# Two two-layer blocks mixing attention, convolution, recurrence and feed-forward, 512 tokens

A Trainium2 kernel in Tile, and a series of changes to it. Each change is traced through the code, then its result is given.

The kernel keeps activations transposed, eight `x` tiles of 128 features by 512 tokens, and walks two layers of a first block and two of a second. Each weight piece, except the block-diagonal ones in `bdt`, is loaded from HBM into `raw` and split into high and low `F32R` parts, and `mm3` sums three matmuls per term in PSUM; ScalarE and VectorE evacuate the banks, with GpSimd adding squares. Attention is written as Python generators, and `Side.beside` traces other projections, convolutions, the recurrence and the gates between their yields. Tiles come from tagged slots (`work`, `gate`, `hl`, `pad`, `hc` and eight PSUM banks); a tile takes a slot at its first write and frees it after its last access. All cross-engine ordering is generated from those tile accesses.

## The inputs

The reference program's inputs, by name, type and shape:

~~~text
x: float32 [1, 512, 1024]
norm_g: float32 [2, 1024]
w_in: float32 [2, 1024, 3584]
w_out: float32 [2, 1024, 1024]
conv_a_w: float32 [2, 31, 256]
conv_a_b: float32 [2, 256]
ln_a_g: float32 [2, 256]
ln_a_b: float32 [2, 256]
conv_b_w: float32 [2, 3, 256]
swa_sink: float32 [2, 4]
na_rpb: float32 [2, 4, 15, 31]
final_norm_g: float32 [1024]
g_mix_2: float32 [2, 1024]
w_in_2: float32 [2, 1024, 4256]
w_pool_grp_2: float32 [2, 4, 64, 64]
pool_scale_2: float32 [2, 256]
w_pool_proj_2: float32 [2, 256, 1024]
g_q_2: float32 [2, 384]
w_q_up_2: float32 [2, 384, 768]
g_kv_2: float32 [2, 256]
w_kv_up_2: float32 [2, 256, 1024]
w_mla_o_2: float32 [2, 512, 1024]
conv_w_2: float32 [2, 4, 256]
conv_b_2: float32 [2, 256]
w_lru_a_2: float32 [2, 4, 64, 64]
b_lru_a_2: float32 [2, 256]
w_lru_x_2: float32 [2, 4, 64, 64]
b_lru_x_2: float32 [2, 256]
lru_lambda_2: float32 [2, 256]
w_lru_proj_2: float32 [2, 256, 1024]
b_gate_2: float32 [2, 3072]
w_out_2: float32 [2, 1024, 1024]
g_ffn_2: float32 [2, 1024]
w_ff1_2: float32 [2, 1024, 4096]
w_ff2_2: float32 [2, 4096, 1024]
g_final_2: float32 [1024]
~~~

## The kernel

This version passes the check below.

~~~python
from contextlib import ExitStack
import numpy as np
import concourse.bass as bass
import concourse.tile as tile
from concourse import mybir
from concourse._compat import with_exitstack
F32 = mybir.dt.float32
F32R = mybir.dt.float32r
I32 = mybir.dt.int32
AF = mybir.ActivationFunctionType
ALU = mybir.AluOpType
AX = mybir.AxisListType
PSUM = bass.MemoryType.PSUM
P = 128
S = 512
D = 1024
KD = D // P
DEPTH = 2
EPS = 1e-6
NEG = -1e30
FLOOR = -3.0e38
CH = 1024
WORK = 11
PROBS = 2
RAW, WBUF = 2, 2
AU, AV, AZ, BB, BC, BX, BZ, CQ, CK, CV, CZ, DQ, DK, DV, DZ = 0, 2, 4, 6, 8, 10, 12, 14, 16, 17, 18, 20, 22, 24, 26
SWA_ORDER = (0, 2, 1, 3)
_VECS = [
    ("norm_g", DEPTH, D), ("conv_a_b", DEPTH, 256), ("ln_a_g", DEPTH, 256), ("ln_a_b", DEPTH, 256),
    ("final_norm_g", 1, D), ("g_mix_2", DEPTH, D), ("pool_scale_2", DEPTH, 256), ("g_q_2", DEPTH, 384),
    ("g_kv_2", DEPTH, 256), ("conv_b_2", DEPTH, 256), ("b_lru_a_2", DEPTH, 256), ("b_lru_x_2", DEPTH, 256),
    ("lru_lambda_2", DEPTH, 256), ("b_gate_2", DEPTH, 3072), ("g_ffn_2", DEPTH, D), ("g_final_2", 1, D),
]
_CONVS = [("conv_a_w", DEPTH, 31), ("conv_b_w", DEPTH, 3), ("conv_w_2", DEPTH, 4)]
HEADED = ("w_pool_grp_2", "w_lru_a_2", "w_lru_x_2")
VCOL = {}
_n = 0
for _name, _l, _w in _VECS:
    VCOL[_name] = (_n, _w // P)
    _n += _l * _w // P
for _name, _l, _w in _CONVS:
    VCOL[_name] = (_n, 2 * _w)
    _n += _l * 2 * _w
NVEC = _n
@with_exitstack
def two_blocks(ctx: ExitStack, tc: tile.TileContext, g: dict):
    nc = tc.nc
    V, A, G, T = nc.vector, nc.scalar, nc.gpsimd, nc.tensor
    cst = ctx.enter_context(tc.tile_pool(name="cst", bufs=1))
    wp = ctx.enter_context(tc.tile_pool(name="wp", bufs=1))
    ap_ = ctx.enter_context(tc.tile_pool(name="act", bufs=1))
    ps = ctx.enter_context(tc.tile_pool(name="ps", bufs=1, space=PSUM))
    cnt = [0]
    def uniq(n):
        cnt[0] += 1
        return f"{n}_{cnt[0]}"
    def work(n="w", shape=(P, S), dt=F32):
        return ap_.tile(list(shape), dt, tag="work", name=uniq(n), bufs=WORK)
    def gate(n="g", shape=(P, S), dt=F32):
        return ap_.tile(list(shape), dt, tag="gate", name=uniq(n), bufs=16)
    def hl(n="hl", dt=F32R):
        return ap_.tile([P, S], dt, tag="hl", name=uniq(n), bufs=32)
    def small(n="s", dt=F32):
        return ap_.tile([P, 8], dt, tag="small", name=uniq(n), bufs=24)
    def mmps(n="mm"):
        return ps.tile([P, S], F32, tag="mm", name=uniq(n), bufs=3)
    def auxps(n="aux"):
        return ps.tile([P, S], F32, tag="aux", name=uniq(n), bufs=1)
    def scps(n="sc"):
        return ps.tile([P, S], F32, tag="sc", name=uniq(n), bufs=2)
    def tps(n="t"):
        return ps.tile([P, S], F32, tag="t", name=uniq(n), bufs=1)
    def ops(n="o"):
        return ps.tile([P, S], F32, tag="o", name=uniq(n), bufs=1)
    x = [ap_.tile([P, S], F32, tag=f"x{k}", name=f"x{k}", bufs=1) for k in range(KD)]
    vec = cst.tile([P, NVEC], F32, name="vec")
    nc.sync.dma_start(out=vec, in_=g["vec"])
    nc.sync.dma_start(out=x[0], in_=g["xT"][0:P, :])
    def col(name, l, c):
        o, w = VCOL[name]
        o += l * w + c
        return vec[:, o : o + 1]
    def const(name, shape):
        t = cst.tile(list(shape), F32, name="c_" + name)
        nc.sync.dma_start(out=t, in_=g[name])
        return t
    ones = cst.tile([P, P], F32, name="ones")
    G.memset(ones, 1.0)
    mean256 = cst.tile([P, P], F32, name="mean256")
    G.memset(mean256, 1.0 / 256)
    ident_r = cst.tile([P, P], F32R, name="ident_r")
    def split(src, hi, lo, scale=None, n=None):
        if scale is None:
            A.activation(hi, src, AF.Copy)
            V.tensor_tensor(lo, src, hi.bitcast(F32), op=ALU.subtract)
        else:
            A.activation(hi, src, AF.Copy, scale=scale)
            V.scalar_tensor_tensor(lo, src, scale, hi.bitcast(F32), op0=ALU.mult, op1=ALU.subtract)
    def split_tile(src, scale=None, n="h"):
        hi, lo = hl(n + "h"), hl(n + "l")
        split(src, hi, lo, scale)
        return hi, lo
    def weights(dram, kk, m):
        n = kk * m
        raw = wp.tile([P, CH], F32, tag="raw", name=uniq("raw"), bufs=RAW)
        nc.sync.dma_start(out=raw[:, :n], in_=dram)
        hi = wp.tile([P, CH], F32R, tag="whi", name=uniq("whi"), bufs=WBUF)
        lo = wp.tile([P, CH], F32R, tag="wlo", name=uniq("wlo"), bufs=WBUF)
        split(raw[:, :n], hi[:, :n], lo[:, :n])
        h = hi[:, :n].rearrange("p (k m) -> p k m", k=kk)
        l = lo[:, :n].rearrange("p (k m) -> p k m", k=kk)
        return h, l
    def mm3(out, terms):
        n = len(terms)
        for i, ((wh, wl), (xh, xl)) in enumerate(terms):
            T.matmul(out, lhsT=wh, rhs=xh, start=(i == 0), stop=False)
            T.matmul(out, lhsT=wh, rhs=xl, start=False, stop=False)
            T.matmul(out, lhsT=wl, rhs=xh, start=False, stop=(i == n - 1))
    def gemm(dram, xs, out=None, w=None):
        kk = len(xs)
        h, l = w or weights(dram, kk, P)
        out = mmps() if out is None else out
        mm3(out, [((h[:, k, :], l[:, k, :]), xs[k]) for k in range(kk)])
        return out
    def token_sums(parts, blocks=4):
        p = auxps("ss")
        for i, t in enumerate(parts):
            T.matmul(p[:, : blocks * P], lhsT=ones, rhs=t[:, : blocks * P], start=(i == 0), stop=(i == len(parts) - 1))
        ss, junk = small("ss"), work("pick")
        for b in range(blocks):
            V.tensor_tensor_reduce(out=junk[:, b * P : (b + 1) * P], in0=p[:, b * P : (b + 1) * P], in1=ident, scale=1.0,
                                   scalar=0.0, op0=ALU.mult, op1=ALU.add, accum_out=ss[:, b : b + 1])
        return ss[:, :blocks]
    def mean_eps(ss, n):
        v = small("v")[:, : ss.shape[1]]
        V.tensor_scalar(v, ss, 1.0 / n, EPS, op0=ALU.mult, op1=ALU.add)
        return v
    def rsqrt(v):
        y, t = small("y")[:, : v.shape[1]], small("t")[:, : v.shape[1]]
        V.tensor_scalar(y.bitcast(I32), v.bitcast(I32), 1, None, op0=ALU.arith_shift_right)
        V.tensor_scalar(y.bitcast(I32), y.bitcast(I32), -1.0, float(0x5F3759DF), op0=ALU.mult, op1=ALU.add)
        for _ in range(3):
            V.tensor_tensor(t, y, y, op=ALU.mult)
            V.scalar_tensor_tensor(t, t, -0.5, v, op0=ALU.mult, op1=ALU.mult)
            V.scalar_tensor_tensor(y, t, 1.5, y, op0=ALU.add, op1=ALU.mult)
        return y
    def spread(y, n="rstd"):
        blocks = y.shape[1]
        yh, yl = small("yh", dt=F32R)[:, :blocks], small("yl", dt=F32R)[:, :blocks]
        V.tensor_copy(yh, y)
        V.tensor_tensor(yl, y, yh.bitcast(F32), op=ALU.subtract)
        p = auxps("sp")
        for b in range(blocks):
            o = p[:, b * P : (b + 1) * P]
            T.matmul(o, lhsT=yh[:, b : b + 1].to_broadcast([P, P]), rhs=ident_r, start=True, stop=False)
            T.matmul(o, lhsT=yl[:, b : b + 1].to_broadcast([P, P]), rhs=ident_r, start=False, stop=True)
        r = ap_.tile([P, S], F32, tag="rstd", name=uniq(n), bufs=3)
        A.activation(r[:, : blocks * P], p[:, : blocks * P], AF.Copy)
        return r
    def rstd_of(parts, n, blocks=4):
        return spread(rsqrt(mean_eps(token_sums(parts, blocks), n)))
    class SumSq:
        def __init__(self, eng=G):
            self.acc, self.last, self.eng = None, None, eng
        def add(self, src, scale=1.0):
            sq = work("sq")[:, : src.shape[1]]
            A.activation(sq, src, AF.Square, scale=scale)
            if self.last is not None:
                if self.acc is None:
                    self.acc = self.last
                else:
                    new = work("sqa")[:, : src.shape[1]]
                    self.eng.tensor_tensor(new, self.acc, self.last, op=ALU.add)
                    self.acc = new
            self.last = sq
        def parts(self, at_once=False):
            if self.acc is None:
                return [self.last]
            if at_once:
                return [self.acc, self.last]
            new = work("sqa")[:, : self.last.shape[1]]
            V.tensor_tensor(new, self.acc, self.last, op=ALU.add)
            return [new]
    def transpose_into(out, in_):
        T.matmul(out, lhsT=in_, rhs=ident, is_transpose=True, start=True, stop=True)
    def rope(t, pm, cos, sin, out):
        rot = auxps("rot")
        T.matmul(rot, lhsT=pm, rhs=t, start=True, stop=True)
        a, b = work("ra"), work("rb")
        V.tensor_tensor(a, t, cos, op=ALU.mult)
        V.tensor_tensor(b, rot, sin, op=ALU.mult)
        V.tensor_tensor(out, a, b, op=ALU.add)
    class Probs:
        def __init__(self, keys):
            self.keys = keys
            self.off = [0]
            for b0, b1 in keys:
                self.off.append(self.off[-1] + (b1 - b0) * P)
        def rows(self, i):
            return self.p[:, self.off[i] : self.off[i + 1]]
        def block(self, i, b):
            o = self.off[i] + (b - self.keys[i][0]) * P
            return self.p[:, o : o + P]
        def softmax(self, score, mask_of, scale, sinks=None, norm=A):
            self.p = ap_.tile([P, 10 * P], F32, tag="prob", name=uniq("p"), bufs=PROBS)
            m, sm = small("m")[:, :4], small("sm")[:, :4]
            for i, (b0, b1) in enumerate(self.keys):
                sc = scps()
                n = (b1 - b0) * P
                score(sc[:, :n], i, b0, b1)
                V.tensor_tensor_reduce(out=self.rows(i), in0=sc[:, :n], in1=mask_of(i), scale=1.0, scalar=FLOOR,
                                       op0=ALU.add, op1=ALU.max, accum_out=m[:, i : i + 1])
                if i == 1:
                    yield
            nm = small("nm")[:, :4]
            if sinks is None:
                V.tensor_scalar(nm, m, -scale, None, op0=ALU.mult)
            else:
                V.tensor_scalar(nm, m, -scale, sinks[1], op0=ALU.mult, op1=ALU.min)
            yield
            for i in range(4):
                A.activation(self.rows(i), self.rows(i), AF.Exp, bias=nm[:, i : i + 1], scale=scale,
                             accum_out=sm[:, i : i + 1])
            if sinks is not None:
                es = small("es")[:, :4]
                A.activation(es, nm, AF.Exp, bias=sinks[0])
                V.tensor_tensor(sm, sm, es, op=ALU.add)
            rs = small("rs")[:, :4]
            V.reciprocal(rs, sm)
            for i in range(4):
                if norm is A:
                    A.activation(self.rows(i), self.rows(i), AF.Copy, scale=rs[:, i : i + 1])
                else:
                    V.tensor_scalar(self.rows(i), self.rows(i), rs[:, i : i + 1], None, op0=ALU.mult)
            yield
    def pv_blocks(pr, v, out):
        for i, (b0, b1) in enumerate(pr.keys):
            n = (b1 - b0) * P
            pt = tps()
            for b in range(b0, b1):
                transpose_into(pt[:, (b - b0) * P : (b - b0 + 1) * P], pr.block(i, b))
            pts = ap_.tile([P, S], F32, tag="pth", name=uniq("pt"), bufs=2)
            A.activation(pts[:, :n], pt[:, :n], AF.Copy)
            for b in range(b0, b1):
                T.matmul(out[:, i * P : (i + 1) * P], lhsT=v(b), rhs=pts[:, (b - b0) * P : (b - b0 + 1) * P],
                         start=(b == b0), stop=(b == b1 - 1))
            if i % 2:
                yield
    def pv_band(pr, v, out):
        for b in range(4):
            q0, q1 = max(b - 1, 0), min(b + 2, 4)
            w = (q1 - q0) * P
            pt = tps()
            for i in range(q0, q1):
                transpose_into(pt[:, (i - q0) * P : (i - q0 + 1) * P], pr.block(i, b))
            hi = ap_.tile([P, S], F32R, tag="pth", name=uniq("pth"), bufs=2)
            lo = ap_.tile([P, S], F32R, tag="ptl", name=uniq("ptl"), bufs=2)
            split(pt[:, :w], hi[:, :w], lo[:, :w])
            vv = v(b)
            seen = q1 if b in (0, 3) else b + 1
            T.matmul(out[:, q0 * P : seen * P], lhsT=vv, rhs=hi[:, : (seen - q0) * P], start=(b == 0), stop=False)
            if seen < q1:
                T.matmul(out[:, seen * P : q1 * P], lhsT=vv, rhs=hi[:, (seen - q0) * P : w], start=False, stop=False)
            T.matmul(out[:, q0 * P : q1 * P], lhsT=vv, rhs=lo[:, :w], start=False, stop=(b == 3))
            if b % 2:
                yield
    def gated(z_ps, R):
        z = work("z")
        V.tensor_tensor(z, z_ps, R, op=ALU.mult)
        t = work("tz")
        A.activation(t, z, AF.Tanh, scale=0.5)
        zz = work("zz")
        V.scalar_tensor_tensor(zz, t, 1.0, z, op0=ALU.add, op1=ALU.mult)
        return zz
    def scaled(p, R, n="e", alloc=work):
        t = alloc(n)
        V.tensor_tensor(t, p, R, op=ALU.mult)
        return t
    first_w = weights(g["w_in"][0, CQ], KD, P)
    for k in range(1, KD):
        nc.sync.dma_start(out=x[k], in_=g["xT"][k * P : (k + 1) * P, :])
    ident = const("ident", (P, P))
    sq = SumSq(V)
    xs = []
    for k in range(KD):
        xs.append(split_tile(x[k], col("norm_g", 0, k), "x"))
        sq.add(x[k])
    hvec = cst.tile([P, NVEC], F32, name="hvec")
    V.tensor_scalar(hvec, vec, 0.5, None, op0=ALU.mult)
    def hcol(name, l, c):
        o, w = VCOL[name]
        o += l * w + c
        return hvec[:, o : o + 1]
    A.activation(ident_r, ident, AF.Copy)
    R = rstd_of(sq.parts(), D)
    class Side:
        def __init__(self, pieces):
            self.pieces, self.got = dict(pieces), {}
            self.order = [n for n, _ in pieces]
        def __getitem__(self, name):
            if name not in self.got:
                self.got[name] = self.pieces[name]()
            return self.got[name]
        def beside(self, main, steps, taps=(), per=0):
            taps = iter(taps)
            done = 0
            for n, _ in enumerate(main):
                while done < len(self.order) and done * steps <= n * len(self.order):
                    self[self.order[done]]
                    done += 1
                for _ in range(per):
                    next(taps, lambda: None)()
            for name in self.order:
                self[name]
    for l in range(DEPTH):
        def proj(c):
            return gemm(g["w_in"][l, c], xs)
        y = [None] * 8
        def finish_y(c, src):
            y[c] = split_tile(src, None, "y")
        def values(t, alloc, n):
            tp = tps()
            for b in range(4):
                transpose_into(tp[:, b * P : (b + 1) * P], t[:, b * P : (b + 1) * P])
            tp = tp.rearrange("p (b w) -> p b w", b=4)
            out = []
            for j in range(2):
                v = alloc(n)
                vv = v.rearrange("p (b w) -> p b w", b=4)
                split(tp[:, :, 64 * j : 64 * j + 64], vv[:, :, :64], vv[:, :, 64:])
                out.append(v)
            return out
        def queries(t, alloc, n):
            out = []
            for j in range(2):
                q = alloc(n)
                a, b = slice(64 * j, 64 * j + 64), slice(64 - 64 * j, 128 - 64 * j)
                split(t[a], q[a], q[b])
                out.append(q)
            return out
        def keys(t, alloc, n):
            kh = alloc(n)
            A.activation(kh, t, AF.Copy)
            out = [kh]
            for j in range(2):
                k = alloc(n)
                a, b = slice(64 * j, 64 * j + 64), slice(64 - 64 * j, 128 - 64 * j)
                V.tensor_tensor(k[a], t[a], kh[a].bitcast(F32), op=ALU.subtract)
                A.activation(k[b], t[a], AF.Copy)
                out.append(k)
            return out
        def band(i):
            return max(i - 1, 0), min(i + 2, 4)
        band_keys = [band(i) for i in range(4)]
        def scores(q, k, j):
            a = slice(64 * j, 64 * j + 64)
            def f(out, i, b0, b1):
                qi, bs = slice(i * P, (i + 1) * P), slice(b0 * P, b1 * P)
                T.matmul(out, lhsT=q[j][a, qi], rhs=k[0][a, bs], start=True, stop=False)
                T.matmul(out, lhsT=q[j][:, qi], rhs=k[1 + j][:, bs], start=False, stop=True)
            return f
        def swa_m(i):
            b0, b1 = band(i)
            return swa_mask[:, (b0 - i + 1) * P : (b1 - i + 1) * P]
        def halves(o, dst, rows):
            u = work("oh")
            A.activation(u[rows], o[64:], AF.Copy)
            V.tensor_tensor(dst[rows], o[:64], u[rows], op=ALU.add)
        def g32(n):
            return gate(n, dt=F32R)
        ts = [scaled(gemm(g["w_in"][l, CQ + c], xs, w=first_w if l + c == 0 else None), R, "cq") for c in range(2)]
        cos, sin = hl("cos", F32), hl("sin", F32)
        nc.sync.dma_start(out=cos, in_=g["cos64"])
        nc.sync.dma_start(out=sin, in_=g["sin64"])
        if l == 0:
            pm64 = const("pm64", (P, P))
            swa_mask = const("swa_mask", (P, 3 * P))
            sink = cst.tile([P, 2 * 4], F32, name="sink")
            nc.sync.dma_start(out=sink, in_=g["sink"].to_broadcast([P, 8]))
            nsink = cst.tile([P, 2 * 4], F32, name="nsink")
            V.tensor_scalar(nsink, sink, -1.0, None, op0=ALU.mult)
        cq = []
        for c in range(2):
            t, r = ts[c], work("cqr")
            rope(t, pm64, cos, sin, r)
            cq.append(queries(r, hl, "cqx"))
        t = scaled(proj(CK), R, "ck")
        r = work("ckr")
        rope(t, pm64, cos, sin, r)
        ck = keys(r, hl, "ckx")
        cv = values(scaled(proj(CV), R, "cv"), hl, "cvx")
        hc, taps = [], []
        def tap(acc, pad, c, k):
            V.scalar_tensor_tensor(acc, pad[:, k : k + S], hcol("conv_a_w", l, c * 31 + k), acc,
                                   op0=ALU.mult, op1=ALU.add)
        for c in range(2):
            v = scaled(proj(AV + c), R, "av")
            t = work("avt")
            A.activation(t, v, AF.Tanh, scale=0.5)
            u = scaled(proj(AU + c), R, "au")
            pad = ap_.tile([P, S + 30], F32, tag="pad", name=uniq("pad"), bufs=3)
            G.memset(pad[:, :15], 0.0)
            G.memset(pad[:, S + 15 :], 0.0)
            V.scalar_tensor_tensor(pad[:, 15 : S + 15], t, 1.0, u, op0=ALU.add, op1=ALU.mult)
            acc = ap_.tile([P, S], F32, tag="hc", name=uniq("hc"), bufs=2)
            V.tensor_scalar(acc, pad[:, 0:S], hcol("conv_a_w", l, c * 31), col("conv_a_b", l, c),
                            op0=ALU.mult, op1=ALU.add)
            for k in range(1, 31):
                taps.append(lambda acc=acc, pad=pad, c=c, k=k: tap(acc, pad, c, k))
            hc.append(acc)
        def swa(side):
            for c in range(2):
                ot = work("oc")
                for j in range(2):
                    h = 4 * l + SWA_ORDER[2 * c + j]
                    pr = Probs(band_keys)
                    yield from pr.softmax(scores(cq[c], ck, j), swa_m, 0.125, (sink[:, h : h + 1], nsink[:, h : h + 1]))
                    o = ops()
                    yield from pv_band(pr, lambda b: cv[j][:, b * P : (b + 1) * P], o)
                    halves(o, ot, slice(64 * j, 64 * j + 64))
                V.tensor_tensor(ot, ot, side["zc", c], op=ALU.mult)
                finish_y(4 + c, ot)
        def scaled_tiles(p, n):
            t = work(n)
            V.tensor_tensor(t.rearrange("p (j r c) -> p r j c", j=4, r=8), p.rearrange("p (r j c) -> p r j c", j=4, r=8),
                            R.rearrange("p (r j c) -> p r j c", j=4, r=8), op=ALU.mult)
            return t
        def na(side):
            for c in range(2):
                ot = work("od")
                for j in range(2):
                    mid, ends = side["bias", c][j]
                    pr = Probs(band_keys)
                    yield from pr.softmax(scores(side["dq", c], side["dk", c], j),
                                          lambda i: ends[:, :256] if i == 0 else ends[:, 256:] if i == 3 else mid[:, :384], 1.0)
                    o = ops()
                    dv = side["dv", c]
                    yield from pv_band(pr, lambda b: dv[j][:, b * P : (b + 1) * P], o)
                    halves(o, ot, slice(64 * j, 64 * j + 64))
                yt = work("yd")
                V.tensor_tensor(yt.rearrange("p (r j c) -> p r j c", j=4, r=8), ot.rearrange("p (j r c) -> p r j c", j=4, r=8),
                                side["zd", c].rearrange("p (r j c) -> p r j c", j=4, r=8), op=ALU.mult)
                finish_y(6 + c, yt)
        def biases(c):
            out = []
            for h in (2 * c, 2 * c + 1):
                mid, ends = gate("bmid"), gate("bends")
                nc.sync.dma_start(out=mid[:, :384], in_=g["rpb"][l, h, :, :384])
                nc.sync.dma_start(out=ends, in_=g["rpb"][l, h, :, 384:])
                out.append((mid, ends))
            return out
        def scaled_keys(c):
            t = scaled_tiles(proj(DK + c), "dkr")
            A.activation(t, t, AF.Copy, scale=0.125)
            return keys(t, g32, "dk")
        def conv_b(c):
            xb = scaled(proj(BX + c), R, "bx")
            cb = scaled(proj(BC + c), R, "bc")
            pad = ap_.tile([P, S + 30], F32, tag="pad", name=uniq("padb"), bufs=3)
            G.memset(pad[:, :1], 0.0)
            G.memset(pad[:, S + 1 : S + 2], 0.0)
            V.tensor_tensor(pad[:, 1 : S + 1], cb, xb, op=ALU.mult)
            return pad
        def gate_b(c):
            pad = side["xb", c]
            acc = work("convb")
            V.tensor_scalar(acc, pad[:, 0:S], col("conv_b_w", l, c * 3), None, op0=ALU.mult)
            for k in range(1, 3):
                V.scalar_tensor_tensor(acc, pad[:, k : k + S], col("conv_b_w", l, c * 3 + k), acc,
                                       op0=ALU.mult, op1=ALU.add)
            bg = scaled(proj(BB + c), R, "bb")
            V.tensor_tensor(bg, acc, bg, op=ALU.mult)
            return bg
        def finish_b(c):
            zz = gated(proj(BZ + c), R)
            V.tensor_tensor(zz, side["hb", c], zz, op=ALU.mult)
            finish_y(2 + c, zz)
        def layer_norm():
            for t in taps:
                t()
            mu = auxps("mu")
            for c in range(2):
                T.matmul(mu, lhsT=mean256, rhs=hc[c], start=(c == 0), stop=(c == 1))
            ssq = SumSq()
            for c in range(2):
                V.tensor_tensor(hc[c], hc[c], mu, op=ALU.subtract)
                ssq.add(hc[c])
            rl = rstd_of(ssq.parts(), 256)
            for c in range(2):
                V.tensor_tensor(hc[c], hc[c], rl, op=ALU.mult)
                t = work("lnt")
                A.activation(t, hc[c], AF.Tanh, bias=hcol("ln_a_b", l, c), scale=hcol("ln_a_g", l, c))
                V.tensor_scalar(hc[c], hc[c], hcol("ln_a_g", l, c), hcol("ln_a_b", l, c), op0=ALU.mult, op1=ALU.add)
                V.scalar_tensor_tensor(hc[c], t, 1.0, hc[c], op0=ALU.add, op1=ALU.mult)
        def finish_a(c):
            side["ln", 0]
            zz = gated(proj(AZ + c), R)
            V.tensor_tensor(zz, hc[c], zz, op=ALU.mult)
            finish_y(c, zz)
        made = {
            "zc": lambda c: gated(proj(CZ + c), R),
            "bias": biases,
            "dq": lambda c: queries(scaled_tiles(proj(DQ + c), "dq"), g32, "dq"),
            "dk": scaled_keys,
            "dv": lambda c: values(scaled_tiles(proj(DV + c), "dv"), g32, "dv"),
            "zd": lambda c: gated(proj(DZ + c), R),
            "xb": conv_b, "hb": gate_b, "yb": finish_b, "ya": finish_a, "ln": lambda c: layer_norm(),
        }
        order = ["zc0", "bias0", "dq0", "zc1", "dk0", "dv0", "xb0", "hb0", "yb0", "zd0", "bias1", "dq1", "dk1", "dv1", "ln0",
                 "xb1", "hb1", "zd1", "yb1", "ya0", "ya1"]
        side = Side([((n[:-1], int(n[-1])), lambda n=n: made[n[:-1]](int(n[-1]))) for n in order])
        taps = iter(taps)
        def attention():
            yield from swa(side)
            yield from na(side)
        side.beside(attention(), 8 * 5, taps, 2)
        sq = SumSq()
        last = l == DEPTH - 1
        sqf = SumSq() if last else None
        nxs = []
        for m in range(KD):
            p = gemm(g["w_out"][l, m], y)
            V.scalar_tensor_tensor(x[m], p, 0.5, x[m], op0=ALU.mult, op1=ALU.add)
            sq.add(x[m])
            if last:
                V.tensor_scalar(x[m], x[m], col("final_norm_g", 0, m), None, op0=ALU.mult)
                sqf.add(x[m])
                nxs.append(split_tile(x[m], col("g_mix_2", 0, m), "x"))
            else:
                nxs.append(split_tile(x[m], col("norm_g", l + 1, m), "x"))
        xs = nxs
        v1 = mean_eps(token_sums(sq.parts()), D)
        if not last:
            R = spread(rsqrt(v1))
        else:
            v2 = small("v2")[:, :4]
            V.tensor_scalar(v2, token_sums(sqf.parts()), 1.0 / D, None, op0=ALU.mult)
            V.scalar_tensor_tensor(v2, v1, EPS, v2, op0=ALU.mult, op1=ALU.add)
            R = spread(rsqrt(v2))
            R1 = spread(rsqrt(v1))
            for m in range(KD):
                V.tensor_tensor(x[m], x[m], R1, op=ALU.mult)
    pm32 = const("pm32", (P, P))
    mla_mask = const("mla_mask", (P, 4 * P))
    o, w = VCOL["lru_lambda_2"]
    lam = vec[:, o : o + DEPTH * w]
    nl = DEPTH * w
    sp4 = cst.tile([P, nl], F32, name="sp4")
    t0, t1, t2, t3 = (cst.tile([P, nl], F32, name=f"spt{i}") for i in range(4))
    A.activation(t0, lam, AF.Abs)
    A.activation(t0, t0, AF.Exp, scale=-1.0)
    V.tensor_scalar(t1, t0, 2.0, None, op0=ALU.add)
    V.reciprocal(t1, t1)
    V.tensor_tensor(t1, t0, t1, op=ALU.mult)
    V.tensor_tensor(t2, t1, t1, op=ALU.mult)
    V.memset(t3, 1.0 / 19)
    for k in range(17, 0, -2):
        V.tensor_tensor(t3, t3, t2, op=ALU.mult)
        V.tensor_scalar(t3, t3, 1.0 / k, None, op0=ALU.add)
    V.tensor_tensor(t3, t3, t1, op=ALU.mult)
    V.tensor_scalar(t0, lam, -1.0, 0.0, op0=ALU.mult, op1=ALU.max)
    V.scalar_tensor_tensor(sp4, t3, 2.0, t0, op0=ALU.mult, op1=ALU.add)
    V.tensor_scalar(sp4, sp4, 4.0, None, op0=ALU.mult)
    invc = cst.tile([P, 2, 16], F32, name="invc")
    nc.sync.dma_start(out=invc, in_=g["invc"])
    for l in range(DEPTH):
        bdt = cst.tile([P, 6, P], F32, tag="bd", name=uniq("bd"), bufs=1)
        nc.sync.dma_start(out=bdt, in_=g["bd"][l])
        bd = {(n, c): bdt[:, 2 * i + c, :] for i, n in enumerate(HEADED) for c in range(2)}
        def proj(c):
            return gemm(g["w_in_2"][l, c], xs)
        cos, sin = gate("cos"), gate("sin")
        nc.sync.dma_start(out=cos, in_=g["cos32"])
        nc.sync.dma_start(out=sin, in_=g["sin32"])
        kl, sqk = [], SumSq()
        for c in range(2):
            t = scaled(proj(5 + c), R, "kl")
            sqk.add(t)
            kl.append(t)
        Rk = rstd_of(sqk.parts(), 256)
        ql, sqq = [], SumSq()
        for c in range(3):
            t = scaled(proj(2 + c), R, "ql")
            sqq.add(t)
            ql.append(split_tile(t, col("g_q_2", l, c), "q"))
        Rq = rstd_of(sqq.parts(), 384)
        ckv = []
        for c in range(2):
            V.tensor_tensor(kl[c], kl[c], Rk, op=ALU.mult)
            ckv.append(split_tile(kl[c], col("g_kv_2", l, c), "c"))
        kr = scaled(proj(7), R, "kr")
        krr = work("krr")
        rope(kr, pm32, cos, sin, krr)
        v = [ap_.tile([P, S], F32, tag="hc", name=uniq("v"), bufs=2) if tt < 2 else hl("v", F32) for tt in range(4)]
        def values():
            vh, vl = weights(g["w_v"][l], 2, S)
            for tt in range(4):
                ts = slice(tt * P, (tt + 1) * P)
                p = mmps("vps")
                mm3(p, [((ckv[k][0][:, ts], ckv[k][1][:, ts]), (vh[:, k, :], vl[:, k, :])) for k in range(2)])
                A.activation(v[tt], p, AF.Copy)
        q, kt, qr = {}, {}, {}
        def qk(c):
            for j in range(2):
                q[2 * c + j], kt[2 * c + j] = gate("q"), gate("k")
            if c % 2 == 0:
                t = scaled(gemm(g["w_q"][l, 4 + c // 2], ql), Rq, "qr")
                qr[c // 2] = work("qrr")
                rope(t, pm32, cos, sin, qr[c // 2])
            for j in range(2):
                r0 = 64 * (c % 2) + 32 * j
                V.tensor_copy(q[2 * c + j][64:96], qr[c // 2][r0 : r0 + 32])
            p = gemm(g["w_q"][l, c], ql)
            for j in range(2):
                V.tensor_tensor(q[2 * c + j][0:64], p[64 * j : 64 * j + 64], Rq[64 * j : 64 * j + 64], op=ALU.mult)
            p = gemm(g["w_k"][l, c], ckv)
            for j in range(2):
                A.activation(kt[2 * c + j][0:64], p[64 * j : 64 * j + 64], AF.Copy)
                A.activation(kt[2 * c + j][64:96], krr[64:96], AF.Copy)
        yo = []
        def mla(c):
            o = ops()
            for h in (2 * c, 2 * c + 1):
                def score(out, i, b0, b1):
                    T.matmul(out, lhsT=q[h][:96, i * P : (i + 1) * P], rhs=kt[h][:96, b0 * P : b1 * P], start=True, stop=True)
                pr = Probs([(0, i + 1) for i in range(4)])
                yield from pr.softmax(score, lambda i: mla_mask[:, (3 - i) * P :], 96 ** -0.5, norm=V)
                yield from pv_blocks(pr, lambda b: v[b][:, 64 * h : 64 * h + 64], o[64 * (h % 2) : 64 * (h % 2) + 64])
            ot = work("ot")
            A.activation(ot, o, AF.Copy)
            yo.append(split_tile(ot, None, "o"))
        ypool = {}
        def pool(c):
            pu = ap_.tile([P, S + 30], F32, tag="pad", name=uniq("padp"), bufs=3)
            G.memset(pu[:, :16], 0.0)
            V.tensor_tensor(pu[:, 16 : S + 16], proj(c), R, op=ALU.mult)
            cur = pu
            mixed = work("mixed")
            w = 1
            wins = (2, 4) if c == 0 else (8, 16)
            while w < wins[1]:
                nxt = ap_.tile([P, S + 30], F32, tag="pad", name=uniq("padd"), bufs=3)
                G.memset(nxt[:, :16], 0.0)
                V.tensor_tensor(nxt[:, 16 : S + 16], cur[:, 16 : S + 16], cur[:, 16 - w : S + 16 - w], op=ALU.add)
                cur = nxt
                w *= 2
                for j in range(2):
                    if w == wins[j]:
                        r0 = 64 * j
                        V.tensor_tensor(mixed[r0 : r0 + 64, 0:16], cur[r0 : r0 + 64, 16:32], invc[r0 : r0 + 64, c, :],
                                        op=ALU.mult)
                        V.tensor_scalar(mixed[r0 : r0 + 64, 16:], cur[r0 : r0 + 64, 32 : S + 16], 1.0 / w, None,
                                        op0=ALU.mult)
            V.tensor_tensor(mixed, mixed, pu[:, 16 : S + 16], op=ALU.subtract)
            p = auxps("pool")
            T.matmul(p, lhsT=bd["w_pool_grp_2", c], rhs=mixed, start=True, stop=True)
            t = work("yp")
            A.activation(t, p, AF.Copy, scale=col("pool_scale_2", l, c))
            ypool[c] = split_tile(t, None, "yp")
        ylru, lru = {}, {}
        def lru_in(c):
            pu = ap_.tile([P, S + 30], F32, tag="pad", name=uniq("padl"), bufs=3)
            G.memset(pu[:, :3], 0.0)
            V.tensor_tensor(pu[:, 3 : S + 3], proj(8 + c), R, op=ALU.mult)
            u = work("u")
            V.tensor_scalar(u, pu[:, 0:S], col("conv_w_2", l, c * 4), col("conv_b_2", l, c), op0=ALU.mult, op1=ALU.add)
            for k in range(1, 4):
                V.scalar_tensor_tensor(u, pu[:, k : k + S], col("conv_w_2", l, c * 4 + k), u, op0=ALU.mult, op1=ALU.add)
            p = auxps("ga")
            T.matmul(p, lhsT=bd["w_lru_a_2", c], rhs=u, start=True, stop=True)
            tr = work("tr")
            A.activation(tr, p, AF.Tanh, bias=hcol("b_lru_a_2", l, c), scale=0.5)
            p = auxps("gx")
            T.matmul(p, lhsT=bd["w_lru_x_2", c], rhs=u, start=True, stop=True)
            ti = work("ti")
            A.activation(ti, p, AF.Tanh, bias=hcol("b_lru_x_2", l, c), scale=0.5)
            V.scalar_tensor_tensor(ti, ti, 1.0, u, op0=ALU.add, op1=ALU.mult)
            V.tensor_scalar(tr, tr, 1.0, sp4[:, 2 * l + c : 2 * l + c + 1], op0=ALU.add, op1=ALU.mult)
            a = work("a")
            A.activation(a, tr, AF.Exp, scale=-1.0)
            A.activation(tr, tr, AF.Tanh)
            a2 = ap_.tile([P, S + 30], F32, tag="pad", name=uniq("a2"), bufs=3)[:, :S]
            A.activation(a2, a, AF.Square)
            V.scalar_tensor_tensor(a2, a2, 1.0, tr, op0=ALU.add, op1=ALU.mult)
            lru[c] = (a, a2, ti)
        def lru_scan():
            for c in range(2):
                a2 = lru[c][1]
                A.activation(a2, a2, AF.Sqrt, scale=0.25)
            for c in range(2):
                a, a2, ti = lru[c]
                V.tensor_tensor(ti, ti, a2, op=ALU.mult)
                V.tensor_tensor_scan(a2, a, ti, 0.0, op0=ALU.mult, op1=ALU.add)
                ylru[c] = split_tile(a2, None, "yl")
        tg1 = {}
        def gate_of(i, m, alloc):
            lg = scaled(proj(10 + 8 * i + m), R, "lg")
            t = alloc("tg")
            A.activation(t, lg, AF.Tanh, bias=hcol("b_gate_2", l, 8 * i + m), scale=0.5)
            return t
        def early_gate(m):
            tg1[m] = gate_of(1, m, gate)
        pieces = [(("pool", c), lambda c=c: pool(c)) for c in range(2)] + [(("lru", c), lambda c=c: lru_in(c)) for c in range(2)]
        pieces += [(("scan", 0), lru_scan)]
        pieces += [(("gate", m), lambda m=m: early_gate(m)) for m in range(KD)]
        side = Side(pieces)
        def heads():
            for c in range(4):
                for i, _ in enumerate(mla(c)):
                    yield
                    if i == 4 and c < 2:
                        qk(c + 2)
                        yield
        side["pool", 0]
        values()
        qk(0)
        side["pool", 1]
        qk(1)
        side.beside(heads(), 42)
        mg = []
        for m in range(KD):
            tg = {0: gate_of(0, m, work), 2: gate_of(2, m, work), 1: tg1[m]}
            h, lo = weights(g["w_br"][l, m], 8, P)
            acc = None
            for i, k0, ops_ in ((0, 0, ypool), (2, 6, ylru), (1, 2, yo)):
                p = mmps("br")
                mm3(p, [((h[:, k0 + k, :], lo[:, k0 + k, :]), ops_[k]) for k in range(len(ops_))])
                t = work("mgt")
                V.scalar_tensor_tensor(t, tg[i], 1.0, p, op0=ALU.add, op1=ALU.mult)
                if acc is None:
                    acc = t
                else:
                    V.tensor_tensor(acc, acc, t, op=ALU.add)
            hi, lo = gate("mh", dt=F32R), gate("ml", dt=F32R)
            split(acc, hi, lo)
            mg.append((hi, lo))
        sq = SumSq()
        hs = []
        for m in range(KD):
            p = gemm(g["w_out_2"][l, m], mg)
            V.scalar_tensor_tensor(x[m], p, 0.5, x[m], op0=ALU.mult, op1=ALU.add)
            sq.add(x[m])
            hs.append(split_tile(x[m], col("g_ffn_2", l, m), "h"))
        rf = rsqrt(mean_eps(token_sums(sq.parts()), D))
        V.tensor_tensor(rf, rf, rf, op=ALU.mult)
        Rf2 = spread(rf)
        sq = SumSq()
        nxs = []
        last = l == DEPTH - 1
        for qt in range(4):
            f = []
            for c in range(8):
                p = gemm(g["w_ff1_2"][l, 8 * qt + c], hs)
                t = work("relu")
                A.activation(t, p, AF.Relu)
                V.tensor_tensor(t, t, t, op=ALU.mult)
                hi, lo = gate("fh", dt=F32R), gate("fl", dt=F32R)
                split(t, hi, lo)
                f.append((hi, lo))
            if last and qt == 3:
                break
            for m in range(KD):
                p = gemm(g["w_ff2_2"][l, qt, m], f)
                t = work("ff")
                V.tensor_tensor(t, p, Rf2, op=ALU.mult)
                V.tensor_tensor(x[m], x[m], t, op=ALU.add)
                if qt == 3:
                    sq.add(x[m])
                    nxs.append(split_tile(x[m], col("g_mix_2", l + 1, m), "x"))
        if not last:
            xs = nxs
            R = rstd_of(sq.parts(), D)
    H = S // 2
    ws = []
    for m in range(KD):
        raw = wp.tile([P, CH], F32, tag="raw", name=uniq("raw"), bufs=RAW)
        nc.sync.dma_start(out=raw, in_=g["w_ff2_2"][DEPTH - 1, 3, m])
        w = [split_tile(raw[:, S * i : S * i + S], None, "wf") for i in range(2)]
        ws.append([tuple(t[:, P * k : P * k + P] for t in w[i]) for i in range(2) for k in range(4)])
    for hf in range(2):
        ts = slice(hf * H, (hf + 1) * H)
        sq = SumSq()
        ot = []
        for m in range(KD):
            p = mmps("mmh")[:, :H]
            mm3(p, [(ws[m][k], (f[k][0][:, ts], f[k][1][:, ts])) for k in range(KD)])
            xm = x[m][:, ts]
            t = work("ff")[:, :H]
            V.tensor_tensor(t, p, Rf2[:, ts], op=ALU.mult)
            V.tensor_tensor(xm, xm, t, op=ALU.add)
            sq.add(xm)
            A.activation(xm, xm, AF.Copy, scale=col("g_final_2", 0, m))
        R = rstd_of(sq.parts(hf == 1), D, 2)
        for m in range(0, KD, 2):
            ot = work("out")
            for j in range(2):
                (G if m + j in (4, 7) else V).tensor_tensor(ot[:, j * H : j * H + H], x[m + j][:, ts], R[:, :H], op=ALU.mult)
            nc.sync.dma_start(out=g["out"][m * P : (m + 2) * P, ts].rearrange("(j p) t -> p j t", j=2),
                              in_=ot.rearrange("p (j t) -> p j t", j=2))
def _tiled(w, cols=None):
    n, k, e = w.shape
    return w.reshape(n, k // P, P, e // P, P).transpose(0, 3, 2, 1, 4)
def _rope_tables(half, copies):
    pos = np.arange(S, dtype=np.float32)
    d = 2 * half
    inv = (10000.0 ** (-np.arange(0, d, 2, dtype=np.float32).astype(np.float64) / d)).astype(np.float32)
    ang = (pos[:, None] * inv[None, :]).astype(np.float32).astype(np.float64)
    c, s = np.cos(ang).astype(np.float32).T, np.sin(ang).astype(np.float32).T
    return np.tile(c, (2 * copies, 1)), np.tile(s, (2 * copies, 1))
def _rotation(half):
    m = np.zeros((P, P), np.float32)
    for b in range(0, P, 2 * half):
        for i in range(half):
            m[b + half + i, b + i] = -1.0
            m[b + i, b + half + i] = 1.0
    return m
def _constants():
    out = {"ident": np.eye(P, dtype=np.float32), "pm64": _rotation(32), "pm32": _rotation(16)}
    out["cos64"], out["sin64"] = _rope_tables(32, 2)
    out["cos32"], out["sin32"] = _rope_tables(16, 4)
    q, k = np.arange(P)[:, None], np.arange(3 * P)[None, :] - P
    out["swa_mask"] = np.where(np.abs(k - q) <= 128, 0.0, NEG).astype(np.float32)
    k = np.arange(4 * P)[None, :] - 3 * P
    out["mla_mask"] = np.where(k <= q, 0.0, NEG).astype(np.float32)
    t = np.arange(16, dtype=np.float32) + 1
    inv = np.empty((P, 2, 16), np.float32)
    for i, w in enumerate((2, 4, 8, 16)):
        inv[64 * (i % 2) : 64 * (i % 2) + 64, i // 2] = (1.0 / np.minimum(t, w)).astype(np.float32)
    out["invc"] = inv
    return out
def _pack(a):
    cols = []
    for name, l, w in _VECS:
        cols.append(a[name].reshape(l * w // P, P).T)
    for name, l, w in _CONVS:
        cols.append(a[name].reshape(l, w, 2, P).transpose(3, 0, 2, 1).reshape(P, l * 2 * w))
    return np.concatenate(cols, axis=1)
def _layout(a):
    d = {"xT": a["x"][0].T, "vec": _pack(a)}
    heads = [64 * h + i for h in SWA_ORDER for i in range(64)]
    cols = np.arange(3584)
    cols[1792:2048] = 1792 + np.array(heads)
    cols[2304:2560] = 2304 + np.array(heads)
    d["w_in"] = _tiled(a["w_in"][:, :, cols])
    rows = np.arange(D)
    rows[512:768] = 512 + np.array(heads)
    d["w_out"] = _tiled(a["w_out"][:, rows, :])
    d["sink"] = a["swa_sink"].reshape(1, 8)
    pad = np.concatenate([a["na_rpb"], np.full((DEPTH, 4, 15, 1), NEG, np.float32)], axis=3)
    qr, qc = np.arange(P)[:, None] // 16, np.arange(P)[:, None] % 16
    rows, cols = [], []
    for j, tiles in ((1, (0, 1, 2)), (0, (0, 1)), (3, (2, 3))):
        key = np.concatenate([np.arange(P) + P * t for t in tiles])[None, :]
        kr, kc = key % P // 16, 16 * (key // P) + key % 16
        c0 = np.clip(16 * j + qc - 8, 0, 48)
        ok = (kc >= c0) & (kc < c0 + 16)
        rows.append(np.broadcast_to(kr - qr + 7, ok.shape))
        cols.append(np.where(ok, np.clip(kc - 16 * j - qc, -15, 15) + 15, 31))
    d["rpb"] = pad[:, :, np.concatenate(rows, axis=1), np.concatenate(cols, axis=1)]
    w = a["w_in_2"]
    d["w_in_2"] = _tiled(np.concatenate([w[..., :896], w[..., 896:928], w[..., 896:928], w[..., 896:928], w[..., 896:928],
                                         w[..., 928:]], axis=2))
    wq = a["w_q_up_2"].reshape(DEPTH, 384, 8, 96)
    d["w_q"] = _tiled(np.concatenate([wq[..., :64].reshape(DEPTH, 384, 512), wq[..., 64:].reshape(DEPTH, 384, 256)], axis=2))
    wk = a["w_kv_up_2"].reshape(DEPTH, 256, 8, 128)
    d["w_k"] = _tiled(wk[..., :64].reshape(DEPTH, 256, 512))
    d["w_v"] = wk[..., 64:].reshape(DEPTH, 2, P, 512).transpose(0, 2, 1, 3)
    d["w_br"] = _tiled(np.concatenate([a["w_pool_proj_2"], a["w_mla_o_2"], a["w_lru_proj_2"]], axis=1))
    d["w_out_2"] = _tiled(a["w_out_2"])
    d["w_ff1_2"] = _tiled(a["w_ff1_2"])
    d["w_ff2_2"] = a["w_ff2_2"].reshape(DEPTH, 4, 8, P, 8, P).transpose(0, 1, 4, 3, 2, 5)
    bd = np.zeros((DEPTH, P, 6, P), np.float32)
    for i, n in enumerate(HEADED):
        for h in range(4):
            r = slice(64 * (h % 2), 64 * (h % 2) + 64)
            bd[:, r, 2 * i + h // 2, r] = a[n][:, h]
    d["bd"] = bd
    d.update(_constants())
    return {n: np.ascontiguousarray(v) for n, v in d.items()}
def kernel(**inputs):
    import concourse.bacc as bacc
    from concourse.bass_utils import run_bass_kernel_spmd
    arrays = _layout({n: np.asarray(v) for n, v in inputs.items()})
    nc = bacc.Bacc("TRN2", target_bir_lowering=False, num_devices=1)
    g = {}
    for n, v in arrays.items():
        g[n] = nc.dram_tensor("in_" + n, v.shape, mybir.dt.from_np(v.dtype), kind="ExternalInput").ap()
    g["out"] = nc.dram_tensor("outT", (D, S), F32, kind="ExternalOutput").ap()
    with tile.TileContext(nc) as tc:
        two_blocks(tc, g)
    r = run_bass_kernel_spmd(nc, [{"in_" + n: v for n, v in arrays.items()}], core_ids=[0])
    return np.ascontiguousarray(r.results[0]["outT"].T)[None]
~~~

## The check

Each version is built for the chip and then run in the instruction-level simulator with its race detector on. The run must end, and the outputs must be finite and agree with the reference within bounds. A version can fail by a data race (a PSUM bank conflict among them), a semaphore race, a deadlock, NaN or inf, wrong values, a read of memory that it has not written, or a refusal by the build. The simulator fills memory that was never written with NaN and refuses most reads of bytes that still belong to an earlier tile. Tile gives a tile its slot at its first write; tiles of one tag take their slots in the order in which the code first writes them, while other ready work may be reordered; a deadlock over slots is found when the kernel is built.

## Change 1, to the kernel above

~~~diff
--- before.py
+++ after.py
@@ -20,7 +20,7 @@
 NEG = -1e30
 FLOOR = -3.0e38
 CH = 1024
-WORK = 11
+WORK = 9
 PROBS = 2
 RAW, WBUF = 2, 2
 AU, AV, AZ, BB, BC, BX, BZ, CQ, CK, CV, CZ, DQ, DK, DV, DZ = 0, 2, 4, 6, 8, 10, 12, 14, 16, 17, 18, 20, 22, 24, 26
@@ -233,25 +233,14 @@
                 else:
                     V.tensor_scalar(self.rows(i), self.rows(i), rs[:, i : i + 1], None, op0=ALU.mult)
             yield
-    def pv_blocks(pr, v, out):
-        for i, (b0, b1) in enumerate(pr.keys):
-            n = (b1 - b0) * P
-            pt = tps()
-            for b in range(b0, b1):
-                transpose_into(pt[:, (b - b0) * P : (b - b0 + 1) * P], pr.block(i, b))
-            pts = ap_.tile([P, S], F32, tag="pth", name=uniq("pt"), bufs=2)
-            A.activation(pts[:, :n], pt[:, :n], AF.Copy)
-            for b in range(b0, b1):
-                T.matmul(out[:, i * P : (i + 1) * P], lhsT=v(b), rhs=pts[:, (b - b0) * P : (b - b0 + 1) * P],
-                         start=(b == b0), stop=(b == b1 - 1))
-            if i % 2:
-                yield
-    def pv_band(pr, v, out):
+    def pv(pr, v, out):
+        met = 0
         for b in range(4):
-            q0, q1 = max(b - 1, 0), min(b + 2, 4)
+            qs = [i for i, (b0, b1) in enumerate(pr.keys) if b0 <= b < b1]
+            q0, q1 = qs[0], qs[-1] + 1
             w = (q1 - q0) * P
             pt = tps()
-            for i in range(q0, q1):
+            for i in qs:
                 transpose_into(pt[:, (i - q0) * P : (i - q0 + 1) * P], pr.block(i, b))
             hi = ap_.tile([P, S], F32R, tag="pth", name=uniq("pth"), bufs=2)
             lo = ap_.tile([P, S], F32R, tag="ptl", name=uniq("ptl"), bufs=2)
@@ -390,6 +379,7 @@
         ck = keys(r, hl, "ckx")
         cv = values(scaled(proj(CV), R, "cv"), hl, "cvx")
         hc, taps = [], []
+        hcs = ap_.tile([P, 2, S], F32, tag="hc", name=uniq("hc"), bufs=1)
         def tap(acc, pad, c, k):
             V.scalar_tensor_tensor(acc, pad[:, k : k + S], hcol("conv_a_w", l, c * 31 + k), acc,
                                    op0=ALU.mult, op1=ALU.add)
@@ -402,7 +392,7 @@
             G.memset(pad[:, :15], 0.0)
             G.memset(pad[:, S + 15 :], 0.0)
             V.scalar_tensor_tensor(pad[:, 15 : S + 15], t, 1.0, u, op0=ALU.add, op1=ALU.mult)
-            acc = ap_.tile([P, S], F32, tag="hc", name=uniq("hc"), bufs=2)
+            acc = hcs[:, c, :]
             V.tensor_scalar(acc, pad[:, 0:S], hcol("conv_a_w", l, c * 31), col("conv_a_b", l, c),
                             op0=ALU.mult, op1=ALU.add)
             for k in range(1, 31):
@@ -416,7 +406,7 @@
                     pr = Probs(band_keys)
                     yield from pr.softmax(scores(cq[c], ck, j), swa_m, 0.125, (sink[:, h : h + 1], nsink[:, h : h + 1]))
                     o = ops()
-                    yield from pv_band(pr, lambda b: cv[j][:, b * P : (b + 1) * P], o)
+                    yield from pv(pr, lambda b: cv[j][:, b * P : (b + 1) * P], o)
                     halves(o, ot, slice(64 * j, 64 * j + 64))
                 V.tensor_tensor(ot, ot, side["zc", c], op=ALU.mult)
                 finish_y(4 + c, ot)
@@ -435,7 +425,7 @@
                                           lambda i: ends[:, :256] if i == 0 else ends[:, 256:] if i == 3 else mid[:, :384], 1.0)
                     o = ops()
                     dv = side["dv", c]
-                    yield from pv_band(pr, lambda b: dv[j][:, b * P : (b + 1) * P], o)
+                    yield from pv(pr, lambda b: dv[j][:, b * P : (b + 1) * P], o)
                     halves(o, ot, slice(64 * j, 64 * j + 64))
                 yt = work("yd")
                 V.tensor_tensor(yt.rearrange("p (r j c) -> p r j c", j=4, r=8), ot.rearrange("p (j r c) -> p r j c", j=4, r=8),
@@ -591,14 +581,15 @@
         kr = scaled(proj(7), R, "kr")
         krr = work("krr")
         rope(kr, pm32, cos, sin, krr)
-        v = [ap_.tile([P, S], F32, tag="hc", name=uniq("v"), bufs=2) if tt < 2 else hl("v", F32) for tt in range(4)]
-        def values():
-            vh, vl = weights(g["w_v"][l], 2, S)
+        vs = {}
+        def values(hh):
+            vv = vs[hh] = ap_.tile([P, 4, 4, P], F32R, tag="hc", name=uniq("vv"), bufs=1)
+            vh, vl = weights(g["w_v"][l, hh], 2, S // 2)
             for tt in range(4):
                 ts = slice(tt * P, (tt + 1) * P)
-                p = mmps("vps")
+                p = mmps("vps")[:, : S // 2]
                 mm3(p, [((ckv[k][0][:, ts], ckv[k][1][:, ts]), (vh[:, k, :], vl[:, k, :])) for k in range(2)])
-                A.activation(v[tt], p, AF.Copy)
+                split(p.rearrange("p (h d) -> p h d", h=4), vv[:, :, tt, :64], vv[:, :, tt, 64:])
         q, kt, qr = {}, {}, {}
         def qk(c):
             for j in range(2):
@@ -619,15 +610,15 @@
                 A.activation(kt[2 * c + j][64:96], krr[64:96], AF.Copy)
         yo = []
         def mla(c):
-            o = ops()
+            ot = work("ot")
             for h in (2 * c, 2 * c + 1):
                 def score(out, i, b0, b1):
                     T.matmul(out, lhsT=q[h][:96, i * P : (i + 1) * P], rhs=kt[h][:96, b0 * P : b1 * P], start=True, stop=True)
                 pr = Probs([(0, i + 1) for i in range(4)])
                 yield from pr.softmax(score, lambda i: mla_mask[:, (3 - i) * P :], 96 ** -0.5, norm=V)
-                yield from pv_blocks(pr, lambda b: v[b][:, 64 * h : 64 * h + 64], o[64 * (h % 2) : 64 * (h % 2) + 64])
-            ot = work("ot")
-            A.activation(ot, o, AF.Copy)
+                o = ops()
+                yield from pv(pr, lambda b: vs[h // 4][:, h % 4, b, :], o)
+                halves(o, ot, slice(64 * (h % 2), 64 * (h % 2) + 64))
             yo.append(split_tile(ot, None, "o"))
         ypool = {}
         def pool(c):
@@ -706,13 +697,15 @@
         side = Side(pieces)
         def heads():
             for c in range(4):
+                if c == 2:
+                    values(1)
                 for i, _ in enumerate(mla(c)):
                     yield
                     if i == 4 and c < 2:
                         qk(c + 2)
                         yield
         side["pool", 0]
-        values()
+        values(0)
         qk(0)
         side["pool", 1]
         qk(1)
@@ -864,7 +857,7 @@
     d["w_q"] = _tiled(np.concatenate([wq[..., :64].reshape(DEPTH, 384, 512), wq[..., 64:].reshape(DEPTH, 384, 256)], axis=2))
     wk = a["w_kv_up_2"].reshape(DEPTH, 256, 8, 128)
     d["w_k"] = _tiled(wk[..., :64].reshape(DEPTH, 256, 512))
-    d["w_v"] = wk[..., 64:].reshape(DEPTH, 2, P, 512).transpose(0, 2, 1, 3)
+    d["w_v"] = wk[..., 64:].reshape(DEPTH, 2, P, 2, 256).transpose(0, 3, 2, 1, 4)
     d["w_br"] = _tiled(np.concatenate([a["w_pool_proj_2"], a["w_mla_o_2"], a["w_lru_proj_2"]], axis=1))
     d["w_out_2"] = _tiled(a["w_out_2"])
     d["w_ff1_2"] = _tiled(a["w_ff1_2"])
~~~

The change merges `pv_blocks` and `pv_band` into `pv`, stores split MLA values per half of the heads in `vs`, packs `hcs` into one tile, and lowers `WORK` to 9. Two things are to be checked: whether nine `work` slots suffice while `ot`, `krr`, `qr` and the `lru` tiles are held, and whether every reader of `vs[0]` can finish before `values(1)` needs the single `hc` slot.

`side.beside(heads(), 42)` places piece 3 of 13, `lru_in(1)`, at yield 10, since 3·42 ≤ 10·13. By then `halves` of head 0 has written `ot`, `qk(2)` has written `qr[1]`, and `lru[0]` keeps `a` and `ti` in `work` (its `a2` has tag `pad`). With `krr`, five slots are held. `u`, `tr` and `ti` make eight; `a` is first written after the last read of `u`, so eight again. The `oh` tile of head 1 then meets seven. No other point in code order passes seven, so nine slots suffice.

In `heads`, `values(1)` follows `if c == 2:`, after `mla(1)` is exhausted. `vs[h // 4]` is `vs[0]` for heads 0 to 3 only, all in `mla(0)` and `mla(1)`, and none of them reads `vs[1]`, so the `hc` slot comes free. It takes 8192 bytes, 4096 more than the old pair, which two dropped `work` slots return.

With causal `keys`, block 0 writes all four query blocks, so cutting later blocks at `b + 1` only splits an accumulation.

Verdict: it passes the check.

Result: the version passed the check.

## Change 2, on top of change 1

~~~diff
--- before.py
+++ after.py
@@ -245,14 +245,18 @@
             hi = ap_.tile([P, S], F32R, tag="pth", name=uniq("pth"), bufs=2)
             lo = ap_.tile([P, S], F32R, tag="ptl", name=uniq("ptl"), bufs=2)
             split(pt[:, :w], hi[:, :w], lo[:, :w])
-            vv = v(b)
-            seen = q1 if b in (0, 3) else b + 1
-            T.matmul(out[:, q0 * P : seen * P], lhsT=vv, rhs=hi[:, : (seen - q0) * P], start=(b == 0), stop=False)
+            seen = q1 if b == 0 else met
+            T.matmul(out[:, q0 * P : seen * P], lhsT=v(b), rhs=hi[:, : (seen - q0) * P], start=(b == 0), stop=False)
             if seen < q1:
-                T.matmul(out[:, seen * P : q1 * P], lhsT=vv, rhs=hi[:, (seen - q0) * P : w], start=False, stop=False)
-            T.matmul(out[:, q0 * P : q1 * P], lhsT=vv, rhs=lo[:, :w], start=False, stop=(b == 3))
+                T.matmul(out[:, seen * P : q1 * P], lhsT=v(b), rhs=hi[:, (seen - q0) * P : w], start=False, stop=False)
+            T.matmul(out[:, q0 * P : q1 * P], lhsT=v(b), rhs=lo[:, :w], start=False, stop=(b == 3))
+            met = q1
             if b % 2:
                 yield
+    def halves(o, dst, rows):
+        u = work("oh")
+        A.activation(u[rows], o[64:], AF.Copy)
+        V.tensor_tensor(dst[rows], o[:64], u[rows], op=ALU.add)
     def gated(z_ps, R):
         z = work("z")
         V.tensor_tensor(z, z_ps, R, op=ALU.mult)
~~~

The change makes `pv` take `seen` from `met`, the end of the query range covered by the previous key block, and adds a definition of `halves` ahead of the layer loops. Two things are to be checked: whether `met` marks exactly the columns of `out` already written, for banded and causal `keys` alike, and whether `halves` is bound to an equivalent function wherever `swa`, `na` and `mla` call it.

In `pv`, `q0` and `q1` bound the query blocks whose `keys` hold `b`. For `band_keys` the ranges at `b` = 0 to 3 are 0–2, 0–3, 1–4 and 2–4, so `met` becomes 2, 3, 4, 4. At `b` = 1 `seen` is 2 and at `b` = 2 it is 3: the first `hi` matmul lands on written columns, the second on one new block. For causal `keys` the ranges are 0–4, 1–4, 2–4 and 3–4; `seen` always equals `q1`, and `hi[:, : (seen - q0) * P]` is all of `hi[:, :w]`. The Trainium skill's PSUM page says a matmul without the first flag adds where the bit is set and overwrites where it is clear. In the bank of `out` only `start=(b == 0)` clears bits, and it clears those of the whole bank, so every column sums all its key blocks.

Both `halves` definitions have the same three lines and bind one local name of `two_blocks`. The new one executes before the loops; the loop's copy rebinds the name before `side.beside` drives `swa` and `na`, and `mla` finds that binding. Every call writes `dst[rows]` alike.

Verdict: it passes the check.

Result: the version passed the check.

## Change 3, to the kernel above

~~~diff
--- before.py
+++ after.py
@@ -390,6 +390,7 @@
         ck = keys(r, hl, "ckx")
         cv = values(scaled(proj(CV), R, "cv"), hl, "cvx")
         hc, taps = [], []
+        hcs = ap_.tile([P, 2, S], F32, tag="hc", name=uniq("hc"), bufs=1)
         def tap(acc, pad, c, k):
             V.scalar_tensor_tensor(acc, pad[:, k : k + S], hcol("conv_a_w", l, c * 31 + k), acc,
                                    op0=ALU.mult, op1=ALU.add)
@@ -402,7 +403,7 @@
             G.memset(pad[:, :15], 0.0)
             G.memset(pad[:, S + 15 :], 0.0)
             V.scalar_tensor_tensor(pad[:, 15 : S + 15], t, 1.0, u, op0=ALU.add, op1=ALU.mult)
-            acc = ap_.tile([P, S], F32, tag="hc", name=uniq("hc"), bufs=2)
+            acc = hcs[:, c, :]
             V.tensor_scalar(acc, pad[:, 0:S], hcol("conv_a_w", l, c * 31), col("conv_a_b", l, c),
                             op0=ALU.mult, op1=ALU.add)
             for k in range(1, 31):
~~~

The change places the two convolution accumulators of each first-block layer in one tile `hcs` under tag `hc` with `bufs=1`, leaving the later `v` tiles unchanged. Two things are to be checked: whether tag `hc`, requested with both `bufs=1` and `bufs=2`, gives `v[0]` and `v[1]` slots they can hold together, and whether the slots at the size of `hcs` fit in SBUF.

The first block calls `hcs = ap_.tile([P, 2, S], F32, tag="hc", name=uniq("hc"), bufs=1)` in each layer, so pool `act` first meets tag `hc` with one slot. The second block then reaches `v = [ap_.tile([P, S], F32, tag="hc", name=uniq("v"), bufs=2) if tt < 2 else hl("v", F32) for tt in range(4)]` in the same pool. Tiles of one tag share one set of `bufs` slots. `v[0]` and `v[1]` need two, because `pv_blocks` reads both for every head. The set was declared with one, and the request at `tt` = 0 asks for two; no single set has both counts.

`hcs` takes 2·512·4 = 4096 bytes per partition. One slot equals the old pair of 2048; two slots would raise `act`, `wp` and `cst` together to about 209 KiB, above the roughly 208 usable by the Trainium skill's SBUF page. That second fault comes later: a slot's size is the maximum over its tag, known only after every request. The conflict of counts is met during the requests, and the build stops at the `v` line.

Verdict: the build refuses it.

Result: the version was refused by the build.

~~~text
AssertionError: In a pool, same tags must have the same bufs, align_bytes and offset, but bufs 2 != 1 or align_bytes 32 != 32 or offset None != None for hc
  line 891, in kernel: two_blocks(tc, g)
  line 595, in two_blocks: v = [ap_.tile([P, S], F32, tag="hc", name=uniq("v"), bufs=2) if tt < 2 else hl("v", F32) for tt in range(4)]
~~~

## Change 4, on top of change 2

~~~diff
--- before.py
+++ after.py
@@ -20,7 +20,7 @@
 NEG = -1e30
 FLOOR = -3.0e38
 CH = 1024
-WORK = 9
+WORK = 7
 PROBS = 2
 RAW, WBUF = 2, 2
 AU, AV, AZ, BB, BC, BX, BZ, CQ, CK, CV, CZ, DQ, DK, DV, DZ = 0, 2, 4, 6, 8, 10, 12, 14, 16, 17, 18, 20, 22, 24, 26
@@ -355,10 +355,6 @@
         def swa_m(i):
             b0, b1 = band(i)
             return swa_mask[:, (b0 - i + 1) * P : (b1 - i + 1) * P]
-        def halves(o, dst, rows):
-            u = work("oh")
-            A.activation(u[rows], o[64:], AF.Copy)
-            V.tensor_tensor(dst[rows], o[:64], u[rows], op=ALU.add)
         def g32(n):
             return gate(n, dt=F32R)
         ts = [scaled(gemm(g["w_in"][l, CQ + c], xs, w=first_w if l + c == 0 else None), R, "cq") for c in range(2)]
~~~

The change lowers `WORK` from 9 to 7 and deletes the definition of `halves` inside the first layer loop. Two things are to be checked: whether seven `work` slots let `lru_in(1)` get all its tiles while `krr`, `qr[1]`, `ot` and the tiles of `lru[0]` may be held, and whether `halves` in `swa`, `na` and `mla` resolves to the definition after `pv`.

`lru_in(1)`, piece 3 of 13, falls at yield 10 of 42. In code order `krr`, `qr[1]`, `ot`, and `a` and `ti` of `lru[0]` hold five slots; `u` and `tr` make seven, and the new `ti` is an eighth. Head 1's `oh` stands behind it in the tag, so `ot` stays held. The readers left of `krr` and `qr[1]` are copies in `qk(3)`. As 3 is odd, `qk(3)` takes no `work` tile and no `aux` bank; its `mm` and weight tiles are next in their tags. Its `gate` tiles bring that tag to 18, less `cos` and `sin`, last read in `qk(2)`: 16 for 16 slots. So these copies are ready, run ahead and free two slots, for `ti` and `a`; `oh` later makes six. Elsewhere the peak is seven, in `sqq`: two `kl`, `t`, three squares and `new`.

`swa`, `na` and `mla` read `halves` as a local of `two_blocks`. The definition after `pv` executes before both loops and is the name's only binding, so every call reaches it and writes the 64 rows asked for.

Verdict: it passes the check.

Result: the version passed the check.
